# A change to a kernel

A Trainium2 kernel in Tile. Each change is traced through the code before it is run; then its result is given, and at the end why.

## The inputs

From the reference program:

~~~python
D_MODEL = 1024
BATCH = 1
SEQ = 256
DEPTH = 2
WINDOWS = (128, 512, 2048)
DILATIONS = (1, 4, 16)
N_GROUPS = 3
HEADS_PER_GROUP = 8
HEAD_DIM = 128
N_ATTN_HEADS = N_GROUPS * HEADS_PER_GROUP
ATTN_OUT_WIDTH = HEADS_PER_GROUP * HEAD_DIM
QKV_WIDTH = N_GROUPS * 3 * HEADS_PER_GROUP * HEAD_DIM
NUM_BUCKETS = 32
MAX_DISTANCE = 2048
LRU_WIDTH = D_MODEL
LRU_BLOCKS = 4
LRU_BLOCK_WIDTH = LRU_WIDTH // LRU_BLOCKS
LRU_CONV_WIDTH = 4
LRU_C = 8.0
D_FF = 3 * D_MODEL
FFN_CONV_WIDTH = 3
RMS_EPS = 1e-6
NEG_INF = -1e30
N_ATTN_LAYERS = (DEPTH + 1) // 2
N_LRU_LAYERS = DEPTH // 2
DEPTH_2 = 1
CTX_LEN = 256
GRID_W = 64
N_HEADS_GDN = 4
N_HEADS_RET = 4
W_GDN = N_HEADS_GDN * HEAD_DIM
W_RET = N_HEADS_RET * HEAD_DIM
MIX_WIDTH = W_GDN + W_RET
IN_COLS = 4 * W_GDN + 4 * N_HEADS_GDN + 4 * W_RET
CONV_K = 5
CHUNK = 64
D_FF_2 = ((8 * D_MODEL + 3 * 256 - 1) // (3 * 256)) * 256
ROPE_THETA = 10000.0
ROPE_SEQ_PAIRS = 16
ROPE_ROW_PAIRS = 24
ROPE_COL_PAIRS = 24
NORM_EPS = 1e-6
def setup_inputs(seed=0):
    out = dict(first_inputs(seed))
    for name, value in second_inputs(seed + 1).items():
        if name != "x":
            out[name + "_2"] = value
    return out
def setup_inputs(seed=0):
    import zlib
    import numpy as np
    out = dict(_drawn_inputs(seed))
    spreads = {}
    factors = {'lru_ga_b': 8.0,
     'lru_gx_b': 8.0,
     'ada_b_2': 3.05,
     'norm_mix_g_2': 3.425,
     'norm_ffn_g_2': 3.069,
     'gdn_a_log_2': 3.271,
     'gdn_norm_g_2': 8.0,
     'ret_norm_g_2': 6.952}
    for name, (base, spread) in spreads.items():
        noise = np.random.default_rng([zlib.crc32(name.encode()), seed]).standard_normal(out[name].shape)
        drawn = base * np.exp(spread * noise) if base else spread * noise
        out[name] = jnp.asarray(drawn.astype(out[name].dtype))
    for name, factor in factors.items():
        out[name] = (out[name] * factor).astype(out[name].dtype)
    return out
~~~

## The kernel

This version passes the check below. Parts that the changes do not touch are left out, as marked.

~~~python
from contextlib import ExitStack
import numpy as np
import concourse.bass as bass
from concourse import mybir
F32 = mybir.dt.float32
F16 = mybir.dt.float16
BF16 = mybir.dt.bfloat16
AF = mybir.ActivationFunctionType
ALU = mybir.AluOpType
AX = mybir.AxisListType
PSUM = bass.MemoryType.PSUM
DRAM = bass.MemoryType.DRAM
SEQ = 256
KT = 8
HEADS = 8
# ... lines 16 to 18 left out
NFF = 24
NFF2 = 22
EPS = 1e-6
SW = 2048.0
SX = 32.0
INV = 1.0 / (SW * SX)
SP1 = 4.0
SP2 = 2.0
SPR = 16384.0
CH = 1024
# ... lines 29 to 31 left out
def _vec_layout():
    spec = [
        ("mix_pre", 16), ("mix_post", 16), ("ffn_pre", 16), ("ffn_post", 16),
        ("fcw", 2 * 3 * 48), ("fcb", 2 * 48),
        ("lcw", 4 * 8), ("lcb", 8), ("gab", 8), ("gxb", 8), ("lam", 8),
        ("adab", 48), ("nmg", 8), ("nfg", 8), ("cw2", 5 * 12), ("gng", 1), ("rng", 1),
# ... lines 38 to 48 left out
class K:
    def __init__(self, tc, ctx, d):
        self.tc, self.nc, self.d = tc, tc.nc, d
        nc = self.nc
        pool = lambda name, bufs, **kw: ctx.enter_context(tc.tile_pool(name=name, bufs=bufs, **kw))
# ... lines 54 to 57 left out
        self.row = pool("row", 2)
        self.ps = pool("ps", 1, space=PSUM)
# ... lines 60 to 65 left out
        nc.sync.dma_start(self.ident, d["ident"])
        self.one = self.const.tile([128, 1], F32, name="one")
        nc.gpsimd.memset(self.one, 1.0)
        self.eps = self.const.tile([128, 1], F32, name="eps")
        nc.gpsimd.memset(self.eps, EPS)
        self.warm = self.const.tile([128, 1], F32, name="warm")
# ... lines 72 to 77 stand in the diff
        while self.credit[name] > 0 and q:
            try:
                self.credit[name] -= next(q[0])
            except StopIteration:
                q.pop(0)
    def v(self, name, i=0, n=None):
        o, m = VEC[name]
        return self.vec[:, o + i:o + i + (m - i if n is None else n)]
    def split(self, hi, lo, src, scale):
        nc = self.nc
        nc.scalar.activation(hi, src, AF.Copy, scale=scale)
        nc.vector.scalar_tensor_tensor(lo, src, scale, hi, op0=ALU.mult, op1=ALU.subtract)
    def weights(self, src):
        nc = self.nc
        out = []
        for c in range(0, src.shape[-1], CH):
            f = self.wf.tile([128, CH], F32, name="wf")
            nc.sync.dma_start(f, src[:, c:c + CH])
            hi = self.ws.tile([128, CH], F16, name="wh")
            lo = self.ws.tile([128, CH], F16, name="wl")
            self.split(hi, lo, f, SW)
            out.append((hi, lo))
        return out
    def raw(self, src):
        f = self.wf.tile([128, CH], F32, name="wf")
        self.nc.sync.dma_start(f, src)
        return f
    def mm3(self, acc, st, mv, start, stop):
        nc = self.nc
        (sh, sl), (mh, ml) = st, mv
        nc.tensor.matmul(acc, sh, mh, start=start, stop=False, skip_group_check=True)
        nc.tensor.matmul(acc, sh, ml, start=False, stop=False, skip_group_check=True)
        nc.tensor.matmul(acc, sl, mh, start=False, stop=stop, skip_group_check=True)
    def mm(self, acc, st, mv, start=True, stop=True):
        self.nc.tensor.matmul(acc, st, mv, start=start, stop=stop, skip_group_check=True)
# ... lines 113 to 116 left out
    def spread(self, col, out=None):
        n = col.shape[-1]
        bc = self.ps.tile([128, n, 128], F32, name="stat") if out is None else out
        for t in range(n):
            self.mm(bc[:, t], col[:, t:t + 1].to_broadcast([128, 128]), self.ident, t == 0, t == n - 1)
        return bc.rearrange("p a b -> p (a b)")
    def rstd(self, st, n):
        nc = self.nc
        m = st.shape[-1]
        s = self.row.tile([128, 8], F32, name="std")
        nc.scalar.activation(s[:, :m], st, AF.Sqrt, scale=1.0 / n, bias=self.eps)
        r = self.row.tile([128, 8], F32, name="rstd")
        nc.vector.reciprocal(r[:, :m], s[:, :m])
        return r[:, :m]
    def sumsq(self, src, scale=1.0):
        nc = self.nc
        nc.scalar.activation(self.warm, self.eps, AF.Sqrt)
        st = self.ps.tile([128, 2], F32, name="stat")
        for k in range(KT):
            sq = self.row.tile([128, SEQ], F32, name="sq", bufs=SQ)
            nc.scalar.activation(sq, src(k), AF.Square, scale=scale)
            for t in range(2):
                self.mm(st[:, t:t + 1], sq[:, TS[t]], self.one, k == 0 and t == 0, k == KT - 1)
# ... lines 140 to 147 stand in the diff
            dst = self.act.tile([128, 2, KT, SEQ], F16, name="h")
# ... lines 149 to 155 stand in the diff
        return hh, hl
    def lazy_norm(self, gain, shift=None):
        nc = self.nc
# ... lines 159 to 186 stand in the diff
            self.mm3(accs[m // 2][:, m % 2], pair(chunk, slice(None), s), mv, start and m % 2 == 0, stop)
    def project_out(self, accs, src, mv, order=range(KT), fill=None):
        order = list(order)
        chunks = []
        for b in range(3):
# ... lines 192 to 201 stand in the diff
            one = ctx.enter_context(tc.tile_pool(name="at1", bufs=1))
            dr = ctx.enter_context(tc.tile_pool(name="atd", bufs=1, space=DRAM))
            h = self.pre_norm(self.v("mix_pre", 0, 8))
            tab = self.bias_table(one, dr)
            if self.second:
                cs = self.ada_vec(one, "c_row")
                pairs = [(cs, self.mod), (self.ada_vec(one, "cc_row"), self.cmod)]
                self.fillers["ada"].append(self.ada_blocks(range(16), pairs, one))
                self.fillers["ada"].append(self.ada_blocks(range(16, 40), pairs[:1], one))
            oh = one.tile([128, HEADS, SEQ], F16, name="oh")
            ol = one.tile([128, HEADS, SEQ], F16, name="ol")
            for p in range(HEADS // 2):
                vh = sb.tile([128, 2, 3, 256], F16, name="vh")
                vl = sb.tile([128, 2, 3, 256], F16, name="vl")
                vc = self.weights(d["w_qkv"][p * 6]) + self.weights(d["w_qkv"][p * 6 + 1])
                for g in range(3):
                    acc = self.up.tile([128, 2, 256], F32, name="u")
                    for t in range(2):
                        for k in range(KT):
                            c, o = vc[g * 2 + k // 4], (k % 4) * 256
                            self.mm3(acc[:, t], pair(h, slice(None), k, TS[t]),
                                     pair(c, slice(None), slice(o, o + 256)), t == 0 and k == 0, k == KT - 1)
                    self.split(vh[:, :, g], vl[:, :, g], acc, INV * SX)
                for s in range(2):
                    self.head(p * 2 + s, s, sb, h, tab, (vh, vl), oh, ol)
                    self.fill(7.0, "ada")
# ... lines 228 to 235 stand in the diff
        nc.gpsimd.memset(rb[32:33], 1.0)
        nc.sync.dma_start(rb[0:32], d["rel_bias"])
        hot = one.tile([33, 3, 384], F32, name="hot")
        nc.sync.dma_start(hot, d["hot"])
        rows = dr.tile([24, 384], F32, name="rows")
        for g in range(3):
            p = self.up.tile([8, 384], F32, name="u")
            self.mm(p, rb[:, g * 8:g * 8 + 8], hot[:, g])
            r = one.tile([8, 384], F32, name="brow")
# ... lines 245 to 247 left out
    def head_bias(self, sb, rows, h):
        tab = sb.tile([128, 3, 256], F32, name="tab")
        src = bass.AP(tensor=rows.tensor, offset=rows.offset + h * 384, ap=[[1, 128], [8 * 384, 3], [1, 256]])
        self.nc.sync.dma_start(tab, src)
        return lambda g0, g1, n: bass.AP(tensor=tab.tensor, offset=tab.offset + g0 * 256 + n - 1,
                                         ap=[tab.ap[0], [256, g1 - g0], [-1, n]])
    def head(self, h, s, sb, hx, tab, vv, oh, ol):
        nc, d = self.nc, self.d
        rev = self.head_bias(sb, tab, h)
        p = h // 2
        parts = []
        for i, name in ((0, "q"), (1, "k")):
            chunks = self.weights(d["w_qkv"][p * 6 + 2 + s * 2 + i])
            t = (sb.tile([128, 3, SEQ], F16, name=name + "h"), sb.tile([128, 3, SEQ], F16, name=name + "l"))
            for g in range(3):
                acc = self.up.tile([128, SEQ], F32, name="u")
                self.tile_fm(acc, chunks[g], hx)
                self.split(t[0][:, g], t[1][:, g], acc, INV * SX)
            parts.append(t)
        q, k = parts
        lg0 = sb.tile([128, 3, 128], F32, name="lg0", bufs=1)
        lg1 = sb.tile([128, 3, 256], F32, name="lg1", bufs=1)
        sc = QSCALE / (SX * SX)
        a = slice(None)
        p0 = self.ps.tile([128, 3, 128], F32, name="acc0")
        for g in range(3):
            self.mm3(p0[:, g], pair(q, a, g, TS[0]), pair(k, a, g, TS[0]), g == 0, g == 2)
        nc.vector.scalar_tensor_tensor(lg0, p0, sc, rev(0, 3, 128), op0=ALU.mult, op1=ALU.add)
        p1 = self.ps.tile([128, 2, 256], F32, name="acc1")
        for g in range(2):
            self.mm3(p1[:, g], pair(q, a, g, TS[1]), pair(k, a, g), g == 0, g == 1)
        nc.vector.scalar_tensor_tensor(lg1[:, 0:2], p1, sc, rev(0, 2, 256), op0=ALU.mult, op1=ALU.add)
        p2 = self.ps.tile([128, 256], F32, name="acc2")
        self.mm3(p2, pair(q, a, 2, TS[1]), pair(k, a, 2), True, True)
        nc.vector.scalar_tensor_tensor(lg1[:, 2:3], p2.unsqueeze(1), sc, rev(2, 3, 256), op0=ALU.mult, op1=ALU.add)
        pr = []
        for i, lg in enumerate((lg0, lg1)):
            mx = self.row.tile([128, 1], F32, name=f"mx{i}")
            nc.vector.reduce_max(mx, lg, axis=AX.XY, negate=True)
            ssum = self.row.tile([128, 1], F32, name=f"ss{i}")
            nc.scalar.activation(lg, lg, AF.Exp, bias=mx, accum_out=ssum)
            ri = self.row.tile([128, 1], F32, name=f"ri{i}")
# ... lines 290 to 292 left out
        pt = (sb.tile([128, 3, 384], F16, name="pth", bufs=1), sb.tile([128, 3, 384], F16, name="ptl", bufs=1))
        for g in range(3):
            tp = self.ps.tile([128, 3, 128], F32, name=f"acc{g}")
# ... lines 296 to 299 left out
        po = self.ps.tile([128, SEQ], F32, name="acc3")
# ... lines 301 to 304 left out
        self.split(oh[:, h], ol[:, h], po, 1.0 / SPR)
    def ffn(self, nff, src, h, evac, sp, accs, fill=0.0, tail=4):
        pend = []
        prods = self.ffp
        for j in range(nff):
            ug, uv, dn = self.weights(src[j])
            u = self.up.tile([128, 2, SEQ], F32, name="u")
            self.tile_fm(u[:, 0], ug, h)
            self.tile_fm(u[:, 1], uv, h, start=False)
            if pend and j <= nff - tail:
                i, c, p = pend.pop(0)
                self.down(accs, c, p, i == 0, False)
            pr = evac(j, u)
            ph = prods.tile([128, SEQ], F16, name="ph")
            pl = prods.tile([128, SEQ], F16, name="pl")
# ... lines 320 to 334 stand in the diff
                                    INV, None, op0=ALU.mult)
            cb = self.v("fcb", layer * 48, 48)
            def evac(j, u):
                gv = sb.tile([128, 2, SEQ], F32, name="gv")
                un = sb.tile([128, 2, SEQ], F32, name="un")
                nc.vector.tensor_tensor(un, u, r.unsqueeze(1).to_broadcast([128, 2, SEQ]), op=ALU.mult)
                u = un
                for s in range(2):
                    w = s * 24 + j
                    nc.scalar.activation(gv[:, s], u[:, s], AF.Identity, scale=cw[:, 2, w:w + 1],
                                         bias=cb[:, w:w + 1])
                    for i in (1, 2):
                        nc.vector.scalar_tensor_tensor(gv[:, s, i:], u[:, s, :-i], cw[:, 2 - i, w:w + 1],
                                                       gv[:, s, i:], op0=ALU.mult, op1=ALU.add)
                ge = sb.tile([128, SEQ], F32, name="ge")
                nc.scalar.activation(ge, gv[:, 0], AF.Gelu_apprx_tanh)
                pr = sb.tile([128, SEQ], F32, name="pr")
# ... lines 352 to 359 stand in the diff
        z, b, s, q, p = (new(c) for c in "zbsqp")
        nc.vector.tensor_scalar(b, y, -1.0, None, op0=ALU.mult)
        nc.vector.tensor_tensor(b, b, y, op=ALU.min)
        nc.scalar.activation(z, b, AF.Exp)
        nc.vector.tensor_scalar(b, z, 2.0, None, op0=ALU.add)
        nc.vector.reciprocal(b, b)
        nc.vector.tensor_tensor(s, z, b, op=ALU.mult)
        nc.vector.tensor_tensor(q, s, s, op=ALU.mult)
        nc.vector.tensor_scalar(p, q, 2.0 / 17, 2.0 / 15, op0=ALU.mult, op1=ALU.add)
        for i in (13, 11, 9, 7, 5, 3, 1):
            nc.vector.tensor_tensor(p, p, q, op=ALU.mult)
# ... lines 371 to 377 stand in the diff
            one = ctx.enter_context(tc.tile_pool(name="lr1", bufs=1))
            m2 = one.tile([128, 8], F32, name="m2")
            lp = self.log1p_exp(self.v("lam"), 8)
            mn = one.tile([128, 8], F32, name="mn")
            nc.vector.tensor_scalar(mn, self.v("lam"), 0.0, None, op0=ALU.min)
            nc.vector.tensor_tensor(m2, lp, mn, op=ALU.subtract)
            nc.vector.tensor_scalar(m2, m2, 2.0, None, op0=ALU.mult)
            hb = one.tile([128, 16], F32, name="hb")
            nc.vector.tensor_scalar(hb, self.vec[:, VEC["gab"][0]:VEC["gab"][0] + 16], 0.5, None, op0=ALU.mult)
# ... lines 387 to 393 stand in the diff
            hs = one.tile([128, KT, SEQ], F32, name="lhs")
            chunks = []
            def project(m):
                if m >= len(chunks):
                    e = min(m + 3, 16)
                    chunks.extend(self.weights(d["w_lin"][:, m * CH:e * CH]))
                acc = self.up.tile([128, SEQ], F32, name="u")
                self.tile_fm(acc, chunks[m], h)
                return acc
            for m in range(KT):
                acc = sb.tile([128, SEQ], F32, name="t0")
                nc.vector.tensor_tensor(acc, project(m), r, op=ALU.mult)
                nc.scalar.activation(xb[:, m], acc, AF.Identity, scale=cw[:, 3, m:m + 1], bias=cb[:, m:m + 1])
                for i in (1, 2, 3):
                    nc.vector.scalar_tensor_tensor(xb[:, m, i:], acc[:, :-i], cw[:, 3 - i, m:m + 1], xb[:, m, i:],
                                                   op0=ALU.mult, op1=ALU.add)
            for half in range(2):
                us, qs = [], []
                for m in range(half * 4, half * 4 + 4):
                    nc.vector.tensor_tensor(ge[:, m], project(KT + m), r, op=ALU.mult)
                    nc.scalar.activation(ge[:, m], ge[:, m], AF.Gelu_apprx_tanh, scale=INV)
# ... lines 415 to 418 left out
                    for w in range(2):
                        acc = self.up.tile([128, SEQ], F32, name="u")
                        for kk in range(2):
                            c = (w * 2 + kk) * 256 + (m % 2) * 128
                            self.mm(acc, gw[:, c:c + 128], xb[:, 2 * n + kk], kk == 0, kk == 1)
                        t = sb.tile([128, SEQ], F32, name=f"t{w}")
                        nc.scalar.activation(t, acc, AF.Tanh, scale=0.5, bias=hb[:, w * 8 + m:w * 8 + m + 1])
                        th.append(t)
                    u = sb.tile([128, SEQ], F32, name="lu", bufs=4)
                    nc.scalar.activation(u, th[0], AF.Tanh, scale=m2[:, m:m + 1], bias=m2[:, m:m + 1])
                    nc.vector.scalar_tensor_tensor(hs[:, m], th[1], 1.0, xb[:, m], op0=ALU.add, op1=ALU.mult)
                    rc = sb.tile([128, SEQ], F32, name="rc")
                    nc.vector.tensor_scalar(rc, u, 1.0, None, op0=ALU.add)
                    nc.vector.reciprocal(rc, rc)
                    q = sb.tile([128, SEQ], F32, name="lq", bufs=4)
                    nc.vector.scalar_tensor_tensor(q, u, 0.0, rc, op0=ALU.max, op1=ALU.mult)
                    nc.vector.tensor_tensor(q, q, rc, op=ALU.mult)
                    nc.vector.tensor_scalar(u, rc, 2.0, -1.0, op0=ALU.mult, op1=ALU.add)
                    us.append(u)
                    qs.append(q)
                for i, m in enumerate(range(half * 4, half * 4 + 4)):
                    u, q = us[i], qs[i]
                    nc.scalar.activation(q, q, AF.Sqrt)
                    nc.vector.tensor_tensor(q, q, hs[:, m], op=ALU.mult)
                    nc.vector.tensor_tensor_scan(hs[:, m], u, q, 0.0, op0=ALU.mult, op1=ALU.add)
                    nc.vector.tensor_tensor(hs[:, m], hs[:, m], ge[:, m], op=ALU.mult)
            accs = self.accs()
            wo = [self.raw(d["w_lo"][:, k * CH:(k + 1) * CH]) for k in range(KT)]
            for k in range(6):
# ... lines 448 to 457 stand in the diff
        nc.sync.dma_start(raw, self.d[name].to_broadcast([128, CH]))
        cs = pool.tile([128, CH], F32, name="s" + name)
        nc.scalar.activation(cs, raw, AF.Tanh, scale=0.5)
        nc.vector.scalar_tensor_tensor(cs, cs, 1.0, raw, op0=ALU.add, op1=ALU.mult)
        return cs
    def ada_blocks(self, blocks, pairs, pool):
        nc = self.nc
        junk = pool.tile([128, CH], F16, name="junk", bufs=1)
# ... lines 466 to 473 left out
        for _, dst in pairs:
            nc.vector.tensor_tensor(dst[:, s], dst[:, s], self.v("adab", blocks[0], len(blocks)), op=ALU.add)
    def setup2(self):
        nc, d, c = self.nc, self.d, self.const
        self.mod = c.tile([128, 48], F32, name="mod")
# ... lines 479 to 484 left out
        self.cgs = c.tile([128, KT], F32, name="cgs")
        self.hg = c.tile([128, 2], F32, name="hg")
        nc.vector.tensor_scalar(self.hg, self.vec[:, VEC["gng"][0]:VEC["gng"][0] + 2], 0.5 * INV, None, op0=ALU.mult)
        nc.sync.dma_start(self.masks, d["masks"])
        big = self.row.tile([128, SEQ], F32, name="sq", bufs=SQ)
# ... lines 490 to 493 left out
        wab = self.row.tile([128, SEQ], F32, name="sq", bufs=SQ)[:, 0:128]
        nc.sync.dma_start(wab, d["w_ab"])
        self.split(self.wab[0], self.wab[1], wab, SW)
        self.cw2 = c.tile([128, 5, 12], F32, name="cw2")
        nc.vector.tensor_scalar(self.cw2, self.v("cw2").rearrange("p (a b) -> p a b", a=5), INV, None, op0=ALU.mult)
# ... lines 499 to 507 left out
    def group(self, name):
        src = self.d["w_in"][["q", "k", "v", "z", "rq", "rk", "rv", "rg"].index(name)]
        return self.weights(src[:, 0:2 * CH]) + self.weights(src[:, 2 * CH:])
    def bank(self, shape):
        self.turn += 1
        n = self.turn % 2 + 2 if self.q_done else self.turn % 4
        return self.ps.tile(shape, F32, name=f"acc{n}")
    def group_fm(self, chunks, h, i):
        acc = self.bank([128, SEQ])
        for k in range(KT):
            o = (k % 2) * 512 + i * 128
            self.mm3(acc, pair(chunks[k // 2], slice(None), slice(o, o + 128)), pair(h, slice(None), k),
                     k == 0, k == KT - 1)
        return acc
    def group_tm(self, chunks, h, t):
        acc = self.bank([128, 512])
        for k in range(KT):
            o = (k % 2) * 512
            self.mm3(acc, pair(h, slice(None), k, TS[t]), pair(chunks[k // 2], slice(None), slice(o, o + 512)),
                     k == 0, k == KT - 1)
        return acc
    def conv_group(self, name, gi, h):
        nc = self.nc
        dst = self.s1.tile([128, NH, SEQ], F32, name="gk" if name == "k" else "gv")
        chunks = self.group(name)
        for i in range(NH):
            acc = self.group_fm(chunks, h, i)
# ... lines 535 to 537 left out
            for s, j in ((slice(2, 256), slice(0, 254)), (slice(1, 256), slice(0, 255)),
                         (slice(0, 255), slice(1, 256)), (slice(0, 254), slice(2, 256))):
                tap = 2 + j.start - s.start
                nc.vector.scalar_tensor_tensor(o[:, s], acc[:, j], self.cw2[:, tap, w:w + 1], o[:, s],
                                               op0=ALU.mult, op1=ALU.add)
            th = self.row.tile([128, SEQ], F32, name="th")
            nc.scalar.activation(th, o, AF.Tanh, scale=0.5)
            nc.vector.scalar_tensor_tensor(o, th, 1.0, o, op0=ALU.add, op1=ALU.mult)
            yield 2.7
        return dst
    def conv_norm(self, dst, extra=1.0):
        nc = self.nc
        st = self.ps.tile([128, 8], F32, name="stat")
        for i in range(NH):
            sq = self.row.tile([128, SEQ], F32, name="sq", bufs=SQ)
            nc.scalar.activation(sq, dst[:, i], AF.Square)
            for t in range(2):
                self.mm(st[:, i * 2 + t:i * 2 + t + 1], sq[:, TS[t]], self.one, i == 0 and t == 0, True)
        r = self.rstd(st, 4)
        yield 1.8
        for i in range(0, NH, 2):
            bc = self.spread(r[:, i * 2:i * 2 + 4], self.gb())
# ... lines 560 to 562 left out
    def token_major(self, src, name, scale=1.0):
        nc = self.nc
        dst = self.s2.tile([128, 2, NH, 128], F32, name="t" + name)
        for t in range(2):
            p = self.gb()
            for i in range(NH):
                nc.tensor.transpose(p[:, i], src[:, i, TS[t]], self.ident)
# ... lines 570 to 572 left out
    def gates(self, h):
# ... lines 574 to 580 left out
        for t in range(2):
            nc.vector.scalar_tensor_tensor(xa[:, t], p[:, t, 0:8], INV, self.v("dtb"), op0=ALU.mult, op1=ALU.add)
        beta = self.s1.tile([128, 2, 8], F32, name="beta")
        nc.scalar.activation(beta, p[:, :, 8:16], AF.Tanh, scale=0.5 * INV)
        nc.vector.tensor_scalar(beta, beta, 0.5, 0.5, op0=ALU.mult, op1=ALU.add)
        yield 1.6
        lp = self.log1p_exp(xa.rearrange("p a b -> p (a b)"), 16)
        gs = self.s1.tile([128, 2, 8], F32, name="gs")
        nc.vector.scalar_tensor_tensor(gs.rearrange("p a b -> p (a b)"), xa.rearrange("p a b -> p (a b)"), 0.0, lp,
                                       op0=ALU.max, op1=ALU.add)
        for t in range(2):
            nc.vector.tensor_tensor(gs[:, t], gs[:, t], self.coef, op=ALU.mult)
        return beta, gs
    def gb(self, shape=(128, NH, 128)):
# ... lines 595 to 597 left out
        return self.ps.tile(list(shape), F32, name="g")
    def tmq(self):
        return self.s3.tile([128, NH, 128], F32, name="tmq", bufs=2)
    def tmp(self):
        return self.s2.tile([128, NH, 128], F32, name="tmp", bufs=5)
    def scale_heads(self, dst, src, cols):
        for i in range(NH):
            self.nc.scalar.activation(dst[:, i], src[:, i], AF.Copy, scale=cols[:, i:i + 1])
    def cumul(self, gs, t, dd, mask):
        g = self.gb()
        for i in range(NH):
            self.mm(g[:, i], gs[:, t, dd * 4 + i:dd * 4 + i + 1].to_broadcast([128, 128]), self.tri[:, dd], i == 0, True)
        return g, lambda: self.mm(g, self.identb, self.maskb[:, mask:mask + 1].to_broadcast([128, NH, 128]), False, True)
    def decays(self, beta, gs):
        nc = self.nc
        sm = self.s2.tile([128, 4, 4, 8], F32, name="sm")
        p = self.ps.tile([128, 4, 8], F32, name="stat")
        for c in range(4):
            t, dd = c // 2, c % 2
            src = gs[:, t, dd * 4:dd * 4 + 4]
            self.mm(p[:, c, 0:4], self.tri[:, dd], src, c == 0, True)
            self.mm(p[:, c, 4:8], self.one.to_broadcast([128, 128]), src, False, True)
# ... lines 620 to 634 left out
    def merge(self, u, sl, di, dt, zt, dd):
        nc = self.nc
        for lv, size in enumerate((16, 32, 64)):
            last = size == 64
            z = self.tmp() if last else zt[lv]
            ze = self.blocks(z, size, 0)
            p = self.gb((128, NH, 64))
            for i in range(NH):
                self.mm(p[:, i], u[:, sl.start + i], self.blocks(dt, size, 0)[:, i], i == 0, True)
# ... lines 644 to 646 left out
            if not last:
                p = self.gb((128, 2, NH, 64))
                for i in range(NH):
                    self.mm(p[:, 0, i], di[:, i], ze[:, i], i == 0, True)
# ... lines 651 to 667 left out
    def gdn(self, k, v, beta, gs, lat=False):
# ... lines 669 to 705 left out
        for b in range(4):
            s = slice(b * 32, b * 32 + 32)
            src = u[s, :, s].rearrange("p n f -> p f n")
# ... lines 709 to 754 left out
        for step in range(2):
            for dd in range(2):
# ... lines 757 to 791 left out
                if not (lat and step == 1):
# ... lines 793 to 799 left out
                    else:
                        for i in range(NH):
                            nc.vector.scalar_tensor_tensor(S[:, i], S[:, i], el[:, i:i + 1], p[:, i],
                                                           op0=ALU.mult, op1=ALU.add)
                    yield 1.5
    def ret_keys(self, h):
# ... lines 806 to 808 left out
        ropec = self.s2.tile([128, 2, 2, 128], F32, name="tmp", bufs=5)
        nc.sync.dma_start(ropec, self.d["rope_ctx"])
        for t in range(2):
            acc = self.group_tm(ch, h, t)
            raw, a = self.tmp(), self.tmp()
            nc.scalar.activation(raw, acc, AF.Copy, scale=INV * QSCALE)
# ... lines 815 to 818 left out
            nc.vector.tensor_tensor(rk[:, t, :, 64:128], a[:, :, 64:128], raw[:, :, 0:64], op=ALU.add)
            yield 5.2
        self.crk = rk
    def ret_ctx(self, h):
        nc = self.nc
        pos = self.row.tile([128, 2, 2], F32, name="rpos")
# ... lines 825 to 827 left out
        for t in range(2):
            acc = self.group_tm(ch, h, t)
            nc.scalar.activation(rv[:, t], acc, AF.Copy, scale=INV)
            yield 5.2
        for dd in range(2):
            p = self.bank([128, NH, 128])
            for t in range(2):
                e = self.row.tile([128, 4], F32, name="rz")
# ... lines 836 to 839 left out
                for i in range(NH):
                    self.mm(p[:, i], kz[:, i], rv[:, t, i], t == 0 and i == 0, t == 1)
                yield 1.0
            nc.scalar.activation(self.R[:, dd], p, AF.Copy)
    def ret_tables(self):
# ... lines 845 to 850 left out
        for i in range(NH):
            e = self.tmq().rearrange("p a b -> p (a b)")[:, 0:384]
            nc.scalar.activation(e, dist[:, 0], AF.Copy, scale=self.lg[:, i:i + 1])
            nc.vector.scalar_tensor_tensor(e, dist[:, 1], self.lg[:, 4 + i:5 + i], e, op0=ALU.mult, op1=ALU.add)
            nc.scalar.activation(e, e, AF.Exp)
            nc.vector.tensor_tensor(self.decay[:, i], e, dist[:, 2], op=ALU.add)
            yield 0.1
    def rope_fm(self, name, h, scale):
# ... lines 859 to 864 left out
        for i in range(NH):
            acc = self.group_fm(ch, h, i)
            sw = self.row.tile([128, SEQ], F32, name="hn", bufs=3)
            nc.scalar.activation(sw[0:64], acc[64:128], AF.Copy, scale=INV * scale)
            nc.scalar.activation(sw[64:128], acc[0:64], AF.Copy, scale=INV * scale)
            nc.vector.scalar_tensor_tensor(dst[:, i], acc, INV * scale, self.ropel[:, 0], op0=ALU.mult, op1=ALU.mult)
            nc.vector.tensor_tensor(sw, sw, self.ropel[:, 1], op=ALU.mult)
            nc.vector.tensor_tensor(dst[:, i], dst[:, i], sw, op=ALU.add)
            yield 2.7
        return dst
    def silu_group(self, name, h):
# ... lines 876 to 878 left out
        for i in range(NH):
            acc = self.group_fm(ch, h, i)
            nc.scalar.activation(dst[:, i], acc, AF.Tanh, scale=0.5 * INV)
            nc.vector.scalar_tensor_tensor(dst[:, i], dst[:, i], 1.0, acc, op0=ALU.add, op1=ALU.mult)
            yield 2.7
        return dst
    def retention(self, h, ys):
# ... lines 886 to 890 left out
        for t in range(2):
            acc = self.group_tm(ch, h, t)
            nc.scalar.activation(rv[:, t], acc, AF.Copy, scale=INV)
# ... lines 894 to 896 left out
        for i in range(NH):
            s = self.bank([128, 2, SEQ])
            for t in range(2):
                self.mm(s[:, t], rk[:, i, TS[t]], rq[:, i], t == 0, True)
# ... lines 901 to 904 left out
            for dd in range(2):
                qx = self.row.tile([128, SEQ], F32, name="hn", bufs=3)
                nc.scalar.activation(qx, self.rrow[:, dd], AF.Exp, scale=self.lg[:, dd * 4 + i:dd * 4 + i + 1])
                nc.vector.tensor_tensor(qx, qx, rq[:, i], op=ALU.mult)
                self.mm(o, self.R[:, dd, i], qx, dd == 0, False)
            for t in range(2):
                self.mm(o, rv[:, t, i], pt[:, t], False, t == 1)
            nc.scalar.activation(oc[:, i], o, AF.Copy)
            yield 2.6
        st = self.ps.tile([128, 8], F32, name="stat")
        for i in range(NH):
            p = self.bank([128, SEQ])
            self.mm(p, self.one.to_broadcast([128, 128]), oc[:, i])
            nc.vector.scalar_tensor_tensor(oc[:, i], p, -1.0 / 128, oc[:, i], op0=ALU.mult, op1=ALU.add)
            sq = self.row.tile([128, SEQ], F32, name="sq", bufs=SQ)
            nc.scalar.activation(sq, oc[:, i], AF.Square)
            for t in range(2):
                self.mm(st[:, i * 2 + t:i * 2 + t + 1], sq[:, TS[t]], self.one, i == 0 and t == 0, True)
            nc.vector.scalar_tensor_tensor(oc[:, i], oc[:, i], self.hg[:, 1:2], sg[:, i], op0=ALU.mult, op1=ALU.mult)
            yield 0.9
        self.finish(st, oc, ys, 4)
        yield 2.0
    def finish(self, st, oc, ys, base):
        nc = self.nc
        r = self.rstd(st, 128)
        for i in range(0, NH, 2):
            bc = self.spread(r[:, i * 2:i * 2 + 4], self.up.tile([128, 4, 128], F32, name="u"))
            nc.vector.tensor_tensor(oc[:, i:i + 2], oc[:, i:i + 2], bc.rearrange("p (a b) -> p a b", a=2), op=ALU.mult)
            s = slice(base + i, base + i + 2)
            self.split(ys[0][:, s], ys[1][:, s], oc[:, i:i + 2], SX)
    def gdn_out(self, sz, ys):
        nc, side = self.nc, self.s3
        st = self.ps.tile([128, 8], F32, name="stat")
        oc = self.s2.tile([128, NH, SEQ], F32, name="y")
        for t in range(2):
            sq = self.tmp().rearrange("p a b -> p (a b)")
            nc.scalar.activation(sq, self.o[t].rearrange("p a b -> p (a b)"), AF.Square)
            for i in range(NH):
                c = i * 2 + t
                self.mm(st[:, c:c + 1], sq[:, i * 128:i * 128 + 128], self.one, t == 0 and i == 0, True)
            nc.vector.scalar_tensor_tensor(oc[:, :, TS[t]], self.o[t], self.hg[:, 0:1], sz[:, :, TS[t]],
                                           op0=ALU.mult, op1=ALU.mult)
        self.finish(st, oc, ys, 0)
    def lat_mod(self, shift, scale, gain, dst):
        nc = self.nc
        nc.vector.scalar_tensor_tensor(dst, scale, 1.0, gain, op0=ALU.add, op1=ALU.mult)
        return dst, shift
    def ctx_norm(self):
        nc = self.nc
        gs, sh = self.lat_mod(self.cmod[:, 0:8], self.cmod[:, 8:16], self.v("nmg"), self.cgs)
        hc = self.s1.tile([128, 2, KT, SEQ], F16, name="hc")
        def src(k):
            t = self.row.tile([128, SEQ], F32, name="th")
            nc.sync.dma_start(t, self.d["ctx"][:, k])
            return t
        self.pre_norm(gs, sh, src=src, dst=hc)
        self.hc = (hc[:, 0], hc[:, 1])
        yield 4.0
    def ctx_plan(self):
        h = self.hc
        def gate():
# ... lines 966 to 973 left out
        self.fillers["b0"] += [key(), gate()]
# ... lines 975 to 977 left out
    def need_q(self):
        while self.q is None:
            self.fill(1.0, "lat")
        return self.q
    def run(self, gen):
        while True:
            try:
                next(gen)
            except StopIteration as e:
                return e.value
    def first_block(self, todo):
        tc = self.tc
# ... lines 990 to 1015 stand in the diff
        ys = (yt[:, 0], yt[:, 1])
        self.lat = True
        beta, gv = self.run(self.gates(h))
        k = self.run(self.conv_group("k", 1, h))
        v = self.run(self.conv_group("v", 2, h))
        self.run(self.conv_norm(k))
        self.run(tables)
        self.q = None
        def others():
# ... lines 1025 to 1027 left out
            yield from self.retention(h, ys)
# ... lines 1029 to 1031 left out
        for cost in self.gdn(k, v, beta, gv, lat=True):
            if self.q_done and self.fillers["lat"] and len(self.fillers["lat"]) == 1 and not self.zq:
                self.fillers["lat"].append(z())
                self.zq = True
            self.fill(self.wrate * cost, "lat")
        if not self.zq:
            self.fillers["lat"].append(z())
        self.fill(1e9, "lat")
# ... lines 1040 to 1053 stand in the diff
                pr = sb.tile([128, SEQ], F32, name="pr")
                nc.vector.scalar_tensor_tensor(pr, u[:, 1], INV, si, op0=ALU.mult, op1=ALU.mult)
# ... lines 1056 to 1077 stand in the diff
def body(tc, ctx, d, out, stop="all", start=None, rate=3.0, gap=6.0, wrate=1.2):
    k = K(tc, ctx, d)
    k.ctx = ctx
    k.rate, k.gap, k.wrate, k.zq = rate, gap, wrate, False
    todo = ORDER[ORDER.index(start) + 1 if start else 0:ORDER.index(stop) + 1]
    k.second = "all" in todo
# ... lines 1084 to 1086 left out
    k.first_block(todo)
# ... lines 1088 to 1139 left out
def layout(i):
# ... lines 1141 to 1144 left out
    parts = {
        "mix_pre": cols(i["norm_mix_pre"], 8), "mix_post": cols(i["norm_mix_post"], 8),
        "ffn_pre": cols(i["norm_ffn_pre"], 8), "ffn_post": cols(i["norm_ffn_post"], 8),
# ... lines 1148 to 1150 left out
        "adab": cols(i["ada_b_2"], 48), "nmg": cols(i["norm_mix_g_2"], 8), "nfg": cols(i["norm_ffn_g_2"], 8),
# ... lines 1152 to 1171 left out
    d["w_o"] = ktiles(i["attn_w_o"][0]).reshape(128, 8192)
    up = i["ffn_w_up"].reshape(2, 8, 128, 2, 24, 128).transpose(0, 4, 2, 3, 1, 5).reshape(2, 24, 128, 2048)
    dn = i["ffn_w_down"].reshape(2, 24, 128, 1024)
    d["w_ffn"] = np.concatenate([up, dn], axis=3)
# ... lines 1176 to 1181 left out
    d["w_o2"] = ktiles(i["w_out_2"][0]).reshape(128, 8192)
    up = i["w_ffn_in_2"].reshape(8, 128, 2, 22, 128).transpose(3, 1, 2, 0, 4).reshape(22, 128, 2048)
    d["w_ffn2"] = np.concatenate([up, i["w_ffn_out_2"].reshape(22, 128, 1024)], axis=2)
# ... lines 1185 to 1198 left out
~~~

## The check

Each version is built for the chip and then run in the instruction-level simulator with its race detector on. The run must end, and the outputs must be finite and agree with the reference within bounds. A version can fail by a data race, a semaphore race, a deadlock, NaN or inf, wrong values, a read of memory that it has not written, or a refusal by the build. The simulator fills memory that was never written with NaN and refuses most reads of bytes that still belong to an earlier tile. Tile gives a tile its slot at its first write; tiles of one tag take their slots in the order in which the code first writes them, while other ready work may be reordered; a deadlock over slots is found when the kernel is built.

## Change 1, to the kernel above

~~~diff
--- before.py
+++ after.py
@@ -72,6 +72,7 @@
         self.fillers = {n: [] for n in FILL}
         self.credit = {n: 0.0 for n in FILL}
         self.lat, self.q_done, self.turn, self.gturn = False, False, 0, 0
+        self.updates = self.hr = None
     def fill(self, budget, name="main"):
         q = self.fillers[name]
         self.credit[name] = min(self.credit[name], 0.0) + budget
@@ -140,8 +141,8 @@
             yield st
     def pre_norm(self, gain, shift=None, src=None, dst=None):
         nc = self.nc
-        src = self.x if src is None else src
-        for st in self.sumsq(src if callable(src) else lambda k: src[:, k]):
+        src = self.current if src is None else src
+        for st in self.sumsq(src):
             pass
         r = self.spread(self.rstd(st, 1024))
         if dst is None:
@@ -149,7 +150,8 @@
         hh, hl = dst[:, 0], dst[:, 1]
         for k in range(KT):
             t = self.row.tile([128, SEQ], F32, name="hn", bufs=3)
-            nc.vector.scalar_tensor_tensor(t, src(k) if callable(src) else src[:, k], gain[:, k:k + 1], r, op0=ALU.mult, op1=ALU.mult)
+            xk = self.x[:, k] if src == self.current else src(k)
+            nc.vector.scalar_tensor_tensor(t, xk, gain[:, k:k + 1], r, op0=ALU.mult, op1=ALU.mult)
             if shift is not None:
                 nc.vector.tensor_scalar(t, t, shift[:, k:k + 1], None, op0=ALU.add)
             self.split(hh[:, k], hl[:, k], t, SX)
@@ -159,28 +161,47 @@
         h = self.act.tile([128, 2, KT, SEQ], F16, name="h")
         gs = self.row.tile([128, KT], F32, name="gs")
         nc.vector.tensor_scalar(gs, gain, SX, None, op0=ALU.mult)
-        sums = self.sumsq(lambda k: self.x[:, k])
+        sums = self.sumsq(self.current)
         for k in range(KT):
+            st = next(sums)
             nc.scalar.activation(h[:, 0, k], self.x[:, k], AF.Copy, scale=gs[:, k:k + 1])
             nc.vector.scalar_tensor_tensor(h[:, 1, k], self.x[:, k], gs[:, k:k + 1], h[:, 0, k],
                                            op0=ALU.mult, op1=ALU.subtract)
-            st = next(sums)
         r = self.act.tile([128, SEQ], F32, name="r")
         nc.scalar.activation(r, self.spread(self.rstd(st, 1024)), AF.Copy)
         return (h[:, 0], h[:, 1]), r
+    def boundary(self, nxt):
+        self.hr = nxt() if nxt else None
+        while self.updates is not None:
+            self.current(0)
     def accs(self):
         return [self.ps.tile([128, 2, SEQ], F32, name=f"acc{i}") for i in range(4)]
-    def post_norm(self, accs, gain, scale):
+    def current(self, k):
+        if self.updates is not None and next(self.updates, None) is None:
+            self.updates = None
+        return self.x[:, k]
+    def post_norm(self, tail, accs, gain, scale, pool):
         nc = self.nc
         gs = self.row.tile([128, KT], F32, name="gs")
         nc.vector.tensor_scalar(gs, gain, scale, None, op0=ALU.mult)
-        yg = self.act.tile([128, KT, SEQ], F32, name="h")
-        for m, st in enumerate(self.sumsq(lambda m: accs[m // 2][:, m % 2], scale)):
+        yg = pool.tile([128, KT, SEQ], F32, name="yg", bufs=1)
+        sums = self.sumsq(lambda m: accs[m // 2][:, m % 2], scale)
+        for m in tail:
+            st = next(sums)
             nc.vector.tensor_scalar(yg[:, m], accs[m // 2][:, m % 2], gs[:, m:m + 1], None, op0=ALU.mult)
-        r = self.spread(self.rstd(st, 1024))
+        r = self.spread(self.rstd(st, 1024), self.ps.tile([128, 2, 128], F32, name="g"))
         for m in range(KT):
             nc.vector.tensor_tensor(yg[:, m], yg[:, m], r, op=ALU.mult)
             nc.vector.tensor_tensor(self.x[:, m], self.x[:, m], yg[:, m], op=ALU.add)
+            yield m + 1
+    def gate_add(self, tail, accs, gate, scale):
+        nc = self.nc
+        gs = self.row.tile([128, KT], F32, name="gs")
+        nc.vector.tensor_scalar(gs, gate, scale, None, op0=ALU.mult)
+        for m in tail:
+            nc.vector.scalar_tensor_tensor(self.x[:, m], accs[m // 2][:, m % 2], gs[:, m:m + 1], self.x[:, m],
+                                           op0=ALU.mult, op1=ALU.add)
+            yield m + 1
     def down(self, accs, chunk, mv, start, stop, ms=None):
         for m in (range(KT) if ms is None else ms):
             s = slice(m * 128, m * 128 + 128)
@@ -192,10 +213,13 @@
             chunks += self.weights(src[:, b * 3 * CH:min(8, b * 3 + 3) * CH])
         for i, k in enumerate(order[:6]):
             self.down(accs, chunks[k], mv(k), i == 0, False)
-        for m in range(KT):
-            for k in order[6:]:
-                self.down(accs, chunks[k], mv(k), False, k == order[7], ms=[m])
-    def attention(self):
+        def tail():
+            for m in range(KT):
+                for k in order[6:]:
+                    self.down(accs, chunks[k], mv(k), False, k == order[7], ms=[m])
+                yield m
+        return tail()
+    def attention(self, nxt):
         nc, tc, d = self.nc, self.tc, self.d
         with ExitStack() as ctx:
             sb = ctx.enter_context(tc.tile_pool(name="at", bufs=2))
@@ -228,8 +252,9 @@
             self.fill(1e9, "ada")
             self.fill(1e9)
             accs = self.accs()
-            self.project_out(accs, d["w_o"], lambda k: (oh[:, k], ol[:, k]))
-            self.post_norm(accs, self.v("mix_post", 0, 8), INV)
+            tail = self.project_out(accs, d["w_o"], lambda k: (oh[:, k], ol[:, k]))
+            self.updates = self.post_norm(tail, accs, self.v("mix_post", 0, 8), INV, one)
+            self.boundary(nxt)
     def bias_table(self, one, dr):
         nc, d = self.nc, self.d
         rb = one.tile([33, 24], F32, name="rb")
@@ -320,15 +345,18 @@
             self.split(ph, pl, pr, sp)
             pend.append((j, dn, (ph, pl)))
             self.fill(fill)
-        for m in range(KT):
-            for i, c, p in pend:
-                self.down(accs, c, p, i == 0, i == nff - 1, ms=[m])
-    def conv_ffn(self, layer):
+        def last():
+            for m in range(KT):
+                for i, c, p in pend:
+                    self.down(accs, c, p, i == 0, i == nff - 1, ms=[m])
+                yield m
+        return last()
+    def conv_ffn(self, layer, nxt):
         nc, tc, d = self.nc, self.tc, self.d
         with ExitStack() as ctx:
             sb = ctx.enter_context(tc.tile_pool(name="ff", bufs=2))
             self.ffp = ctx.enter_context(tc.tile_pool(name="ffp", bufs=6))
-            h, r = self.lazy_norm(self.v("ffn_pre", layer * 8, 8))
+            h, r = self.hr
             self.fill(1e9, "b0") if layer == 0 else self.fill(self.gap)
             cw = sb.tile([128, 3, 48], F32, name="cw", bufs=1)
             nc.vector.tensor_scalar(cw, self.v("fcw", layer * 144, 144).rearrange("p (a b) -> p a b", a=3),
@@ -352,8 +380,9 @@
                 nc.vector.tensor_tensor(pr, ge, gv[:, 1], op=ALU.mult)
                 return pr
             accs = self.accs()
-            self.ffn(NFF, d["w_ffn"][layer], h, evac, SP1, accs, fill=0.0 if layer == 0 else self.rate)
-            self.post_norm(accs, self.v("ffn_post", layer * 8, 8), 1.0 / (SW * SP1))
+            tail = self.ffn(NFF, d["w_ffn"][layer], h, evac, SP1, accs, fill=0.0 if layer == 0 else self.rate)
+            self.updates = self.post_norm(tail, accs, self.v("ffn_post", layer * 8, 8), 1.0 / (SW * SP1), sb)
+            self.boundary(nxt)
     def log1p_exp(self, y, n):
         nc = self.nc
         new = lambda s: self.row.tile([128, 16], F32, name="lp" + s)[:, :n]
@@ -371,7 +400,7 @@
             nc.vector.tensor_scalar(p, p, 2.0 / i, None, op0=ALU.add)
         nc.vector.tensor_tensor(p, p, s, op=ALU.mult)
         return p
-    def lru(self):
+    def lru(self, nxt):
         nc, tc, d = self.nc, self.tc, self.d
         with ExitStack() as ctx:
             sb = ctx.enter_context(tc.tile_pool(name="lr", bufs=2))
@@ -387,7 +416,7 @@
             cw = one.tile([128, 4, 8], F32, name="lcw")
             nc.vector.tensor_scalar(cw, self.v("lcw").rearrange("p (a b) -> p a b", a=4), INV, None, op0=ALU.mult)
             cb = self.v("lcb")
-            h, r = self.lazy_norm(self.v("mix_pre", 8, 8))
+            h, r = self.hr
             self.fill(1e9, "b1")
             xb = one.tile([128, KT, SEQ], F32, name="xb")
             ge = one.tile([128, KT, SEQ], F32, name="lge")
@@ -448,10 +477,13 @@
                 for m in range(KT):
                     self.mm(accs[m // 2][:, m % 2], wo[k][:, m * 128:m * 128 + 128], hs[:, k],
                             k == 0 and m % 2 == 0, False)
-            for m in range(KT):
-                for k in (6, 7):
-                    self.mm(accs[m // 2][:, m % 2], wo[k][:, m * 128:m * 128 + 128], hs[:, k], False, k == 7)
-            self.post_norm(accs, self.v("mix_post", 8, 8), 1.0)
+            def tail():
+                for m in range(KT):
+                    for k in (6, 7):
+                        self.mm(accs[m // 2][:, m % 2], wo[k][:, m * 128:m * 128 + 128], hs[:, k], False, k == 7)
+                    yield m
+            self.updates = self.post_norm(tail(), accs, self.v("mix_post", 8, 8), 1.0, one)
+            self.boundary(nxt)
     def ada_vec(self, pool, name):
         nc = self.nc
         raw = self.wf.tile([128, CH], F32, name="wf")
@@ -990,26 +1022,35 @@
         if self.second:
             self.s1 = self.ctx.enter_context(tc.tile_pool(name="s1", bufs=1))
             self.fillers["main"].append(self.ctx_norm())
+        norms = {"ffn0": lambda: self.lazy_norm(self.v("ffn_pre", 0, 8)),
+                 "lru": lambda: self.lazy_norm(self.v("mix_pre", 8, 8)),
+                 "ffn1": lambda: self.lazy_norm(self.v("ffn_pre", 8, 8)),
+                 "all": self.mod_norm}
+        nxt = {a: norms[b] if b in todo else None for a, b in zip(ORDER, ORDER[1:])}
+        if todo[0] in norms:
+            self.hr = norms[todo[0]]()
         if "attn" in todo:
-            self.attention()
+            self.attention(nxt["attn"])
         if self.second:
             self.ctx_plan()
         if "ffn0" in todo:
-            self.conv_ffn(0)
+            self.conv_ffn(0, nxt["ffn0"])
         if "lru" in todo:
-            self.lru()
+            self.lru(nxt["lru"])
         if self.second:
             self.s2 = self.ctx2.enter_context(tc.tile_pool(name="s2", bufs=1))
             self.fillers["main"].append(self.core())
         if "ffn1" in todo:
-            self.conv_ffn(1)
+            self.conv_ffn(1, nxt["ffn1"])
         self.fill(1e9)
+    def mod_norm(self):
+        gs, sh = self.lat_mod(self.mod[:, 0:8], self.mod[:, 8:16], self.v("nmg"), self.cgs)
+        return self.pre_norm(gs, sh)
     def block2(self):
         nc, tc, d = self.nc, self.tc, self.d
         self.s3 = self.ctx2.enter_context(tc.tile_pool(name="s3", bufs=1))
         tables = self.ret_tables()
-        gs, sh = self.lat_mod(self.mod[:, 0:8], self.mod[:, 8:16], self.v("nmg"), self.cgs)
-        h = self.pre_norm(gs, sh)
+        h = self.hr
         self.fillers["b3"] += self.ret
         self.fill(1e9, "b3")
         yt = self.s1.tile([128, 2, KT, SEQ], F16, name="hc")
@@ -1040,14 +1081,14 @@
         self.gdn_out(self.sz, ys)
         self.lat = False
         accs = self.accs()
-        self.project_out(accs, d["w_o2"], lambda k: (ys[0][:, k], ys[1][:, k]), order=(4, 5, 6, 7, 0, 1, 2, 3))
-        self.gate_add(accs, self.mod[:, 16:24], INV)
+        tail = self.project_out(accs, d["w_o2"], lambda k: (ys[0][:, k], ys[1][:, k]), order=(4, 5, 6, 7, 0, 1, 2, 3))
+        self.updates = self.gate_add(tail, accs, self.mod[:, 16:24], INV)
+        gs, sh = self.lat_mod(self.mod[:, 24:32], self.mod[:, 32:40], self.v("nfg"), self.cgs)
+        h = self.pre_norm(gs, sh)
         self.ctx2.close()
         with ExitStack() as ctx:
             sb = ctx.enter_context(tc.tile_pool(name="f2", bufs=2))
             self.ffp = ctx.enter_context(tc.tile_pool(name="f2p", bufs=6))
-            gs, sh = self.lat_mod(self.mod[:, 24:32], self.mod[:, 32:40], self.v("nfg"), self.cgs)
-            h = self.pre_norm(gs, sh)
             def evac(j, u):
                 si = sb.tile([128, SEQ], F32, name="si")
                 nc.scalar.activation(si, u[:, 0], AF.Silu, scale=INV)
@@ -1056,22 +1097,15 @@
                 return pr
             accs = self.accs()
             self.fillers["main"].append(self.ada_blocks(range(40, 48), [(self.ada_vec(sb, "c_row"), self.mod)], sb))
-            self.ffn(NFF2, d["w_ffn2"], h, evac, SP2, accs, fill=0.5)
+            tail = self.ffn(NFF2, d["w_ffn2"], h, evac, SP2, accs, fill=0.5)
             self.fill(1e9)
-            self.gate_add(accs, self.mod[:, 40:48], 1.0 / (SW * SP2))
-        for st in self.sumsq(lambda k: self.x[:, k]):
-            pass
+            self.updates = self.gate_add(tail, accs, self.mod[:, 40:48], 1.0 / (SW * SP2))
+            for st in self.sumsq(self.current):
+                pass
         r = self.spread(self.rstd(st, 1024))
         for k in range(KT):
             nc.vector.scalar_tensor_tensor(self.x[:, k], self.x[:, k], self.v("fing")[:, k:k + 1], r,
                                            op0=ALU.mult, op1=ALU.mult)
-    def gate_add(self, accs, gate, scale):
-        nc = self.nc
-        gs = self.row.tile([128, KT], F32, name="gs")
-        nc.vector.tensor_scalar(gs, gate, scale, None, op0=ALU.mult)
-        for m in range(KT):
-            nc.vector.scalar_tensor_tensor(self.x[:, m], accs[m // 2][:, m % 2], gs[:, m:m + 1], self.x[:, m],
-                                           op0=ALU.mult, op1=ALU.add)
     def store(self, out):
         self.nc.sync.dma_start(out, self.x)
 ORDER = ("attn", "ffn0", "lru", "ffn1", "all")
~~~

### Trace

1. Hunks in order.
- `__init__`: `self.updates = self.hr = None`.
- `pre_norm`: the default source becomes the method `self.current`; `xk` is read from `self.x` when `src == self.current`.
- `lazy_norm`: sums over `self.current`; `next(sums)` moves ahead of the reads of `self.x[:, k]`.
- `boundary`, `current`: new. They step the `self.updates` generator.
- `post_norm`, `gate_add`: become generators taking a `tail`. `yg` leaves tag `h` of `act` for a caller's pool (8 KiB per partition); `r` goes to PSUM tag `g`.
- `project_out`, `ffn`, `lru`: the last matmuls become generators yielding `m`.
- `attention`, `conv_ffn`, `lru`: take `nxt`; the latter two read `self.hr`.
- `first_block`: the `norms` and `nxt` tables; `mod_norm` is split out of `block2`.
- `block2`: `pre_norm` moves before `ctx2.close()`, and the final sums move inside the `with`.

2. Does `current(k)` finish column k before it returns it? `post_norm` runs its whole tail before the column loop and yields 1 after updating `self.x[:, 0]`, 5 after column 4, 8 after column 7. `sumsq` calls `src(0)` to `src(7)` once each, so call k performs update k. No yielded value is None, so the generator is not dropped early. `boundary` then calls `current(0)` once more, gets None and clears `updates`. In `lazy_norm`, `st = next(sums)` precedes both reads of `self.x[:, k]`, so h uses updated columns. `gate_add` has the same count.

3. Could a generator be entered while it is running? The inner `sumsq` in `post_norm` has a source over `accs`, not `current`. `ctx_norm` passes its own `src`, which differs from the bound method and goes through `src(k)`. Two accesses of `self.current` compare equal, so the main path takes `self.x[:, k]`. Re-entry does not occur.

4. Nested slots. The outer `sumsq` calls `self.ps.tile(... name="stat")` and `self.row.tile(... name="sq")`, and only then does `src(0)` run the inner `sumsq`, which uses the same tags. With one `stat` slot this looks like a hold-and-wait. The slot comes at the first write, however. The inner `stat` is written first, and its last reader is the Sqrt in `rstd`. The outer one is first written by its matmul after update 0. The eight inner `sq` tiles are likewise written and read before the outer one. No cycle forms.

5. Would `r` of `post_norm` collide with the outer `stat`? `r` must live through update 7, while the outer `stat` is written from k=0. `r` is in `self.ps.tile([128, 2, 128], F32, name="g")`, a different live tile. `spread` has n=2, fills `bc[:, 0]` and `bc[:, 1]`, with start only at t=0, and returns [128, 256]. The multiply reads `yg` from SBUF and `r` from PSUM, one PSUM tensor input, which the Trainium skill's PSUM page allows on VectorE.

6. Tag `gs` in `row`, two slots. `lazy_norm` writes one and holds it to k=7; `post_norm` writes a second and reads it in its tail loop. Two are live at once. The next boundary's tiles come after both are finished. `std` and `rstd` are consumed by the spread before the outer pair is written.

7. Tail arithmetic. In `project_out`, m=0 issues k=`order[6]`, `order[7]`, stops at `order[7]`, then yields 0. Square and scale read `accs[0][:, 0]`, then m=1 writes the other half of the same bank. m=4 opens `accs[2]`, and m=7 ends `accs[3]`. No late matmul carries start, so no `has_written` bits are cleared beneath a partial sum. As for the bank conflict of PE write against ACT or DVE read, Tile serialises same-bank accesses within a tensor. `st` exists after eight trips. The `ffn` tail covers all of `pend` for each m, and `lru` closes with k=7.

8. Tag `h` in `act`. The new h is first written after the tail, when every matmul on the old h has been issued earlier in the code. With even one slot the old readers come first. The new `r` in `act` is written at the end of `lazy_norm`, after the last `evac` or `project` that reads the old one. `yg` is read only by updates, and `boundary` drains those before the owning pool closes.

9. The tables. `zip(ORDER, ORDER[1:])` gives attn→ffn0, ffn0→lru, lru→ffn1, ffn1→all. The gains are `ffn_pre` 0, `mix_pre` 8, `ffn_pre` 8 and `mod_norm`, matching the removed calls. `mod_norm` reads `mod[:, 0:16]`, which the `ada` fillers over blocks 0 to 39 write; these are drained in `attention`. `cgs` was used by `ctx_norm`, drained by `self.fill(1e9)` there too, so overwriting it is ordered.

10. `mod_norm` now runs before the `self.fill(1e9)` that ends `first_block`, so `core()` may be paused. Could it hold a `g` tile then? If so, the new `g` write would wait on a read that comes later in code, a deadlock if that read in turn depends on the new write or on work behind it. In the printed places, the scan of `gdn` consumes `p` before `yield 1.5`. The consumers after `spread(..., self.gb())` in `conv_norm`, the users of `cumul` and parts of `merge` are left out. No printed yield of `core()`'s generators falls between a `g` write and its read. For `stat`, the old `post_norm` took it at this same pause, in the same place between filler steps.

11. `block2`. `updates` is set, then `pre_norm` runs `gate_add` and its tail before `ctx2.close()`; `ys` is in `s1`, still open. After eight yields the generator is not exhausted, but no work remains after the last yield, so replacing it loses nothing. In the second half, `fill(1e9)` runs before the deferred tail. The filler has written `mod[:, 40:48]` by then, before `gate_add` reads it, since `gs` is computed at the first `next`. The pending `dn` chunks and `ph`/`pl` stay live through that fill. `ada_blocks` prints only `junk` and the vector add; its load lines are left out. The final `sumsq` is inside the `with`, so `ffp` is open for the tail.

12. Space: the pool of each block that calls `post_norm` gains 8 KiB for `yg`. The bufs of `wf`, `ws` and `act` are left out, so no total can be formed.

13. Weighing: data order, slots under nesting, flags, tables and operand rules all close on printed lines. The riskiest new access is the `stat` tile of the nested `sumsq`, closed by first-write slots together with the move of `r` to `name="g"`. What remains is an unseen `g` holder at a paused filler (deadlock), and less likely the SBUF total. The forecast is a pass.

Verdict before the run: it passes the check (chance of passing: 71 in 100).

### Result

The version passed the check.

## Why change 1 passed

A near version read memory that it had not written, or went out of bounds:

~~~text
RuntimeError: Attempt to read data for sbuf tensor mod_87 (id: 12) accessed memory that's uninitialized
~~~

From that version to this one:

~~~diff
--- before.py
+++ after.py
@@ -214,8 +214,10 @@
         for i, k in enumerate(order[:6]):
             self.down(accs, chunks[k], mv(k), i == 0, False)
-        for m in range(KT):
-            for k in order[6:]:
-                self.down(accs, chunks[k], mv(k), False, k == order[7], ms=[m])
-            yield m
+        def tail():
+            for m in range(KT):
+                for k in order[6:]:
+                    self.down(accs, chunks[k], mv(k), False, k == order[7], ms=[m])
+                yield m
+        return tail()
     def attention(self, nxt):
         nc, tc, d = self.nc, self.tc, self.d
@@ -344,8 +346,10 @@
             pend.append((j, dn, (ph, pl)))
             self.fill(fill)
-        for m in range(KT):
-            for i, c, p in pend:
-                self.down(accs, c, p, i == 0, i == nff - 1, ms=[m])
-            yield m
+        def last():
+            for m in range(KT):
+                for i, c, p in pend:
+                    self.down(accs, c, p, i == 0, i == nff - 1, ms=[m])
+                yield m
+        return last()
     def conv_ffn(self, layer, nxt):
         nc, tc, d = self.nc, self.tc, self.d
@@ -1095,4 +1099,5 @@
             self.fillers["main"].append(self.ada_blocks(range(40, 48), [(self.ada_vec(sb, "c_row"), self.mod)], sb))
             tail = self.ffn(NFF2, d["w_ffn2"], h, evac, SP2, accs, fill=0.5)
+            self.fill(1e9)
             self.updates = self.gate_add(tail, accs, self.mod[:, 40:48], 1.0 / (SW * SP2))
             for st in self.sumsq(self.current):
~~~

The easiest place to break is the second `gate_add` of `block2`. It reads `self.mod[:, 40:48]`, which only the filler `ada_blocks(range(40, 48), ...)` writes. Python decides the order: a function containing `yield` runs nothing until its first `next`.

In the near version `ffn` contained the `yield`, so `tail = self.ffn(...)` issued nothing. At the first `next`, `gate_add` issued `nc.vector.tensor_scalar(gs, gate, scale, ...)` before `for m in tail` started `ffn` and its `self.fill(fill)`. No drain stood between them either. The message names `mod_87`, uninitialized; columns 40 to 47 are likely, since blocks 0 to 39 are drained in `attention` by `self.fill(1e9, "ada")`.

Here `ffn` is an ordinary function that runs its loop and returns `last()`. Its `self.fill(fill)` calls, 0.5 in each of the 22 trips, already run the filler to its end before the generator is first stepped, at `for st in self.sumsq(self.current):`; the `self.fill(1e9)` after it finds nothing left to drain. By the code `self.fill(1e9)` alone, without `return last()`, would order write before read too; `return last()` alone was not run. The kernel before the change had the same `self.fill(1e9)` between `ffn` and `gate_add`.

The nested `sumsq` also holds: inner `stat` is written and read before the outer one's first write, and `r` sits in tag `g`.

On a chip. No chip run of this version is shown, and a pass in the simulator leaves that open.

The trace in hindsight. The forecast was right. Step 11 decided it: the filler has written `mod[:, 40:48]` before `gate_add` reads it, "since gs is computed at the first `next`". Steps 4 and 5 close the nested `stat` tiles. The counts of eight updates plus one exhausting call, the two `gs` slots and the 8 KiB `yg` recount correctly. Step 10 rested partly on left-out users of tag `g`, and step 12 on left-out pool sizes; the pass settles both for the build and the simulator.

To carry over. When a helper becomes a generator, find which statement first steps it, and check that every filler writing its operands is drained before that step; a call to a function containing `yield` issues no instruction.
